# Rework of the closing stage of the MLP down projection: squares, gain, row norm, residual add and store of the output rows

A Trainium2 kernel in Tile, reviewed for correctness before it was run.

## The reference

~~~python
import math
import jax
import jax.numpy as jnp
from jax import lax
import numpy as np
D_MODEL = 1024
BATCH = 1
SEQ = 1024
DEPTH = 1
HYENA_WIDTH = D_MODEL // 2
ATTN_WIDTH = D_MODEL - HYENA_WIDTH
ATTN_HEAD_DIM = 64
ATTN_HEADS = ATTN_WIDTH // (2 * ATTN_HEAD_DIM)
IN_WIDTH = 3 * HYENA_WIDTH + 3 * ATTN_WIDTH
FILTER_EMB_DIM = 33
FILTER_ORDER = 64
FILTER_TARGET = 1e-2
FILTER_FAST_DECAY_PCT = 0.3
FILTER_SLOW_DECAY_PCT = 1.5
D_FF = 4 * D_MODEL
ROPE_THETA = 10000.0
Q_BLOCK = 128
NORM_EPS = 1e-6
SUBLN_EPS = 1e-5
kernel_name = 'hybrid_hyena_diffattn_encoder_block'
F32 = jnp.float32
def rms_norm(x, gain, eps=NORM_EPS):
    xf = x.astype(F32)
    y = xf * lax.rsqrt(jnp.mean(xf * xf, axis=-1, keepdims=True) + eps)
    return (y * gain.astype(F32)).astype(x.dtype)
def short_conv_centred(u, w, b):
    L = u.shape[1]
    up = jnp.pad(u, ((0, 0), (1, 1), (0, 0)))
    return up[:, 0:L] * w[0] + up[:, 1:L + 1] * w[1] + up[:, 2:L + 2] * w[2] + b
def hyena_positional_features(L):
    bands = (FILTER_EMB_DIM - 1) // 2
    t = jnp.linspace(0.0, 1.0, L, dtype=F32)[:, None]
    w = (2.0 * math.pi / L) * jnp.arange(L, dtype=F32)[:, None]
    f = jnp.linspace(1e-4, bands - 1, bands, dtype=F32)[None, :]
    fw = f * w
    return jnp.concatenate([t, jnp.cos(fw), -jnp.sin(fw)], axis=-1)
def hyena_decay_window(L):
    t = jnp.linspace(0.0, 1.0, L, dtype=F32)[:, None]
    max_decay = math.log(FILTER_TARGET) / FILTER_FAST_DECAY_PCT
    min_decay = math.log(FILTER_TARGET) / FILTER_SLOW_DECAY_PCT
    deltas = jnp.linspace(min_decay, max_decay, HYENA_WIDTH, dtype=F32)[None, :]
    return jnp.exp(-t * jnp.abs(deltas))
def implicit_filters(z, decay, w1, b1, w2, b2, w3, b3, w4, freq):
    freq = freq.astype(F32)
    h = jnp.sin(freq * (z @ w1.astype(F32) + b1.astype(F32)))
    h = jnp.sin(freq * (h @ w2.astype(F32) + b2.astype(F32)))
    h = jnp.sin(freq * (h @ w3.astype(F32) + b3.astype(F32)))
    h = (h @ w4.astype(F32)).reshape(z.shape[0], 2, HYENA_WIDTH)
    h = h * decay[:, None, :]
    return h[:, 0], h[:, 1]
def fft_conv(u, h):
    L = u.shape[1]
    n = 2 * L
    uf = jnp.fft.rfft(u, n=n, axis=1)
    hf = jnp.fft.rfft(h, n=n, axis=0)
    return jnp.fft.irfft(uf * hf[None], n=n, axis=1)[:, :L]
def bidirectional_long_conv(u, h_fwd, h_bwd, bias):
    u32 = u.astype(F32)
    y_fwd = fft_conv(u32, h_fwd)
    y_bwd = jnp.flip(fft_conv(jnp.flip(u32, axis=1), h_bwd), axis=1)
    return y_fwd + y_bwd + u32 * bias.astype(F32)
def hyena_mixer(u, conv_w, conv_b, h_fwd, h_bwd, filt_bias):
    u = short_conv_centred(u, conv_w, conv_b)
    x0, x1, v = jnp.split(u, 3, axis=-1)
    y = bidirectional_long_conv(v * x1, h_fwd, h_bwd, filt_bias)
    return (y * x0.astype(F32)).astype(u.dtype)
def rope_tables(L):
    inv = ROPE_THETA ** (-jnp.arange(0, ATTN_HEAD_DIM, 2, dtype=F32) / ATTN_HEAD_DIM)
    ang = jnp.arange(L, dtype=F32)[:, None] * inv[None, :]
    ang = jnp.concatenate([ang, ang], axis=-1)
    return jnp.cos(ang), jnp.sin(ang)
def apply_rope(x, cos, sin):
    x = x.astype(F32)
    x1, x2 = jnp.split(x, 2, axis=-1)
    rot = jnp.concatenate([-x2, x1], axis=-1)
    return x * cos[None, :, None, None, :] + rot * sin[None, :, None, None, :]
def differential_attention(q, k, v, lam):
    B, S = q.shape[0], q.shape[1]
    nb = S // Q_BLOCK
    qb = q.reshape(B, nb, Q_BLOCK, ATTN_HEADS, 2, ATTN_HEAD_DIM).transpose(1, 0, 3, 4, 2, 5)
    kt = k.transpose(0, 2, 3, 1, 4)
    vt = v.astype(F32).transpose(0, 2, 1, 3)
    def block(q_blk):
        s = jnp.einsum('bhcqd,bhcsd->bhcqs', q_blk, kt)
        p = jax.nn.softmax(s, axis=-1)
        w = p[:, :, 0] - lam * p[:, :, 1]
        return jnp.einsum('bhqs,bhse->bhqe', w, vt)
    o = lax.map(block, qb)
    return o.transpose(1, 0, 3, 2, 4).reshape(B, S, ATTN_HEADS, 2 * ATTN_HEAD_DIM)
def setup_inputs(seed: int = 0) -> dict:
    key = jax.random.key(seed)
    ks = jax.random.split(key, 32)
    def nrm(k, shape, std):
        return std * jax.random.normal(k, shape, F32)
    def gain(k, n):
        return 1.0 + nrm(k, (DEPTH, n), 0.01)
    return {
        'x': jax.random.normal(ks[0], (BATCH, SEQ, D_MODEL), F32),
        'attn_pre_gain': gain(ks[1], D_MODEL),
        'attn_post_gain': gain(ks[2], D_MODEL),
        'w_in': nrm(ks[3], (DEPTH, D_MODEL, IN_WIDTH), D_MODEL ** -0.5),
        'conv_w': nrm(ks[4], (DEPTH, 3, 3 * HYENA_WIDTH), 3 ** -0.5),
        'conv_b': nrm(ks[5], (DEPTH, 3 * HYENA_WIDTH), 0.02),
        'filt_w1': nrm(ks[6], (DEPTH, FILTER_EMB_DIM, FILTER_ORDER), FILTER_EMB_DIM ** -0.5),
        'filt_b1': nrm(ks[7], (DEPTH, FILTER_ORDER), 0.1),
        'filt_w2': nrm(ks[8], (DEPTH, FILTER_ORDER, FILTER_ORDER), FILTER_ORDER ** -0.5),
        'filt_b2': nrm(ks[9], (DEPTH, FILTER_ORDER), 0.1),
        'filt_w3': nrm(ks[10], (DEPTH, FILTER_ORDER, FILTER_ORDER), FILTER_ORDER ** -0.5),
        'filt_b3': nrm(ks[11], (DEPTH, FILTER_ORDER), 0.1),
        'filt_w4': nrm(ks[12], (DEPTH, FILTER_ORDER, 2 * HYENA_WIDTH), 0.02),
        'filt_freq': 1.0 + nrm(ks[13], (DEPTH, FILTER_ORDER), 0.01),
        'filt_bias': nrm(ks[14], (DEPTH, HYENA_WIDTH), 1.0),
        'lam_q1': nrm(ks[15], (DEPTH, ATTN_HEAD_DIM), 0.1),
        'lam_k1': nrm(ks[16], (DEPTH, ATTN_HEAD_DIM), 0.1),
        'lam_q2': nrm(ks[17], (DEPTH, ATTN_HEAD_DIM), 0.1),
        'lam_k2': nrm(ks[18], (DEPTH, ATTN_HEAD_DIM), 0.1),
        'subln_gain': gain(ks[19], 2 * ATTN_HEAD_DIM),
        'w_out': nrm(ks[20], (DEPTH, HYENA_WIDTH + ATTN_WIDTH, D_MODEL), (HYENA_WIDTH + ATTN_WIDTH) ** -0.5),
        'mlp_pre_gain': gain(ks[21], D_MODEL),
        'mlp_post_gain': gain(ks[22], D_MODEL),
        'w_up': nrm(ks[23], (DEPTH, D_MODEL, D_FF), D_MODEL ** -0.5),
        'w_down': nrm(ks[24], (DEPTH, D_FF, D_MODEL), D_FF ** -0.5),
    }
def reference(x, attn_pre_gain, attn_post_gain, w_in, conv_w, conv_b, filt_w1, filt_b1, filt_w2, filt_b2,
              filt_w3, filt_b3, filt_w4, filt_freq, filt_bias, lam_q1, lam_k1, lam_q2, lam_k2, subln_gain,
              w_out, mlp_pre_gain, mlp_post_gain, w_up, w_down):
    B, S, _ = x.shape
    z = hyena_positional_features(S)
    decay = hyena_decay_window(S)
    cos, sin = rope_tables(S)
    scale = ATTN_HEAD_DIM ** -0.5
    for l in range(DEPTH):
        h = rms_norm(x, attn_pre_gain[l])
        proj = h @ w_in[l]
        u_hy = proj[..., :3 * HYENA_WIDTH]
        q, k, v = jnp.split(proj[..., 3 * HYENA_WIDTH:], 3, axis=-1)
        h_fwd, h_bwd = implicit_filters(z, decay, filt_w1[l], filt_b1[l], filt_w2[l], filt_b2[l],
                                        filt_w3[l], filt_b3[l], filt_w4[l], filt_freq[l])
        y_hy = hyena_mixer(u_hy, conv_w[l], conv_b[l], h_fwd, h_bwd, filt_bias[l])
        q = apply_rope(q.reshape(B, S, ATTN_HEADS, 2, ATTN_HEAD_DIM), cos, sin) * scale
        k = apply_rope(k.reshape(B, S, ATTN_HEADS, 2, ATTN_HEAD_DIM), cos, sin)
        v = v.reshape(B, S, ATTN_HEADS, 2 * ATTN_HEAD_DIM)
        lam_init = 0.8 - 0.6 * math.exp(-0.3 * l)
        lam = (jnp.exp(jnp.sum(lam_q1[l].astype(F32) * lam_k1[l].astype(F32)))
               - jnp.exp(jnp.sum(lam_q2[l].astype(F32) * lam_k2[l].astype(F32))) + lam_init)
        o = differential_attention(q, k, v, lam)
        o = rms_norm(o, subln_gain[l], SUBLN_EPS) * (1.0 - lam_init)
        y_attn = o.reshape(B, S, ATTN_WIDTH).astype(x.dtype)
        mix = jnp.concatenate([y_hy, y_attn], axis=-1) @ w_out[l]
        x = x + rms_norm(mix, attn_post_gain[l])
        h = rms_norm(x, mlp_pre_gain[l])
        y = jnp.square(jax.nn.relu(h @ w_up[l])) @ w_down[l]
        x = x + rms_norm(y, mlp_post_gain[l])
    return x
_first_inputs = setup_inputs
def setup_inputs(seed=0):
    import zlib
    import numpy as np
    out = dict(_first_inputs(seed))
    spreads = {}
    factors = {'attn_pre_gain': 10.722,
     'attn_post_gain': 38.949,
     'filt_freq': 8.0,
     'lam_k1': 21.609,
     'lam_k2': 37.626,
     'subln_gain': 64.0,
     'mlp_pre_gain': 52.516,
     'mlp_post_gain': 61.947,
     'conv_b': 5.595,
     'lam_q1': 5.043,
     'lam_q2': 3.303}
    for name, (base, spread) in spreads.items():
        noise = np.random.default_rng([zlib.crc32(name.encode()), seed]).standard_normal(out[name].shape)
        drawn = base * np.exp(spread * noise) if base else spread * noise
        out[name] = jnp.asarray(drawn.astype(out[name].dtype))
    for name, factor in factors.items():
        out[name] = (out[name] * factor).astype(out[name].dtype)
    return out
_narrow_inputs = setup_inputs
def setup_inputs(seed=0):
    out = dict(_narrow_inputs(seed))
    wider = {'attn_post_gain': 5.67,
     'lam_k2': 12.0,
     'subln_gain': 12.0,
     'mlp_pre_gain': 6.35,
     'mlp_post_gain': 7.49}
    for name, times in wider.items():
        mean = out[name].mean()
        out[name] = (mean + times * (out[name] - mean)).astype(out[name].dtype)
    return out
_drawn_inputs = setup_inputs
def setup_inputs(seed=0):
    import zlib
    import numpy as np
    out = dict(_drawn_inputs(seed))
    spreads = {}
    factors = {'lam_k2': 8.0, 'subln_gain': 8.0, 'conv_b': 2.673}
    for name, (base, spread) in spreads.items():
        noise = np.random.default_rng([zlib.crc32(name.encode()), seed]).standard_normal(out[name].shape)
        drawn = base * np.exp(spread * noise) if base else spread * noise
        out[name] = jnp.asarray(drawn.astype(out[name].dtype))
    for name, factor in factors.items():
        out[name] = (out[name] * factor).astype(out[name].dtype)
    return out
~~~

## The kernel before

This version passed the check below.

Parts that the change does not touch are left out, as marked.

~~~python
import math
import concourse.bass as bass
import concourse.tile as tile
from concourse import mybir
from concourse.masks import make_identity
from concourse._compat import with_exitstack
F32 = mybir.dt.float32
F32R = mybir.dt.float32r
I32 = mybir.dt.int32
AF = mybir.ActivationFunctionType
ALU = mybir.AluOpType
AX = mybir.AxisListType
PSUM = bass.MemoryType.PSUM
P = 128
D = 1024
L = 1024
KT = D // P
HW = 512
NH = 4
DH = 64
NF = 32
EPS = 1e-6
SUB_EPS = 1e-5
ORDER = (4, 8, "mlp", 5, 9, "s0", 6, 10, "s1", 7, 11)
LAG = 2
LAG2 = 4
CONV_LAG = 8.0
EHS = "PV"
EWG = ("VPPVVVVVV", "PPVVVVVVV")
EWU = ("V" * 9, "V" * 9)
EUV = "VPVPVPVV"
ELV = "PP"
EIV = "PPP"
EYC = "AP"
EWO = "PP"
EWL = "AV"
WL = 5
PSTEP = (11, 12, 15, 16, 19, 20, 23, 24)
VSTEP = (0, 1, 2, 3, 4, 5, 6, 7)
WSTEP = (25, 26, 27, 28, 29, 31, 32, 33)
NB = (1, 3)
LAGW = 2
SPL = (2, 1)
LDI = 3
STK = 3
TAIL = ((0, 0, (0, 1)), (1, 0, (2, 3)), (2, 0, (4, 5)), (3, 0, (6,)), (4, 1, (0, 1, 2, 3)), (5, 0, (7,)), (5, 1, (4, 5, 6, 7)))
LASTCUT = ((0, 512), (512, 256), (768, 256))
ET = mybir.EngineType
MAN = {ET.PE, ET.DVE, ET.Activation}
HALF = math.sqrt(0.5)
LAM_INIT = 0.8 - 0.6 * math.exp(0.0)
MAGIC = 12582912.0
PI_LO = 3.1415925
# ... lines 54 to 57 left out
def encoder_block(ctx, tc, a, out):
# ... lines 59 to 61 left out
    V = nc.vector
    G = nc.gpsimd
    cp = ctx.enter_context(tc.tile_pool(name="cp", bufs=1))
    sm = ctx.enter_context(tc.tile_pool(name="sm", bufs=4))
    S = ctx.enter_context(tc.tile_pool(name="S", bufs=1))
    ps = ctx.enter_context(tc.tile_pool(name="ps", bufs=1, space=PSUM))
    turn = [0]
    NBUF = {"A": 32, "B": 12, "W": 6, "T": 8, "U": 6}
    def slot(tag, shape, dt, name):
        return S.tile(shape, dt, tag=tag, bufs=NBUF[tag], name=name)
    def bank(name, tag=None):
# ... lines 73 to 75 left out
        return ps.tile([P, 512], F32, tag=tag, bufs=2 if tag == "t" else 1, name=name)
    def bank2(name):
        return ps.tile([P, 1024], F32, tag="b2", bufs=2, name=name)
    def f32(t):
        return t.bitcast(F32)
    def rsqrt(v, n, name):
        r = sm.tile([P, n], F32, tag=f"rs_r{n}", bufs=2, name=name + "_r")
        h = sm.tile([P, n], F32, tag=f"rs_h{n}", bufs=2, name=name + "_h")
        t = sm.tile([P, n], F32, tag=f"rs_t{n}", bufs=2, name=name + "_t")
# ... lines 85 to 96 left out
    def mean_rstd(ssq, n, name):
        v = sm.tile([P, n], F32, tag="rs_v", name=name + "_v")
        r = sm.tile([P, n], F32, tag="rs_r", name=name + "_r")
        t = sm.tile([P, n], F32, tag="rs_t", name=name + "_t")
# ... lines 101 to 117 left out
    eps_t = cp.tile([P, 1], F32, name="eps_t")
    V.memset(eps_t, EPS)
    warm = cp.tile([P, 1], F32, name="warm")
    act(out=warm, in_=eps_t, func=AF.Sqrt)
    ident = cp.tile([P, P], F32, name="ident")
    make_identity(nc, ident)
    ones = cp.tile([P, 1], F32, name="ones")
# ... lines 125 to 145 left out
    cols = cp.tile([P, 64], F32, name="cols")
    sub8 = cp.tile([P, 1], F32, name="sub8")
    gcols = cp.tile([P, 8], F32, name="gcols")
# ... lines 149 to 207 left out
    ssq = cp.tile([P, 8], F32, name="ssq")
# ... lines 209 to 216 left out
    def norm1_t(hf, k):
        tp = bank(f"n1t{hf}_{k}")
        for i in range(4):
            nc.tensor.transpose(out=tp[:, i * P:(i + 1) * P], in_=xn[4 * hf + i][:, k * P:(k + 1) * P], identity=ident)
        hi = slot("A", [P, 512], F32R, f"hT{k}_{hf}_0")
        lo = slot("A", [P, 512], F32R, f"hT{k}_{hf}_1")
        act(out=hi, in_=tp, func=AF.Identity, scale=pre_gain(k))
        V.scalar_tensor_tensor(out=lo, in0=tp, scalar=pre_gain(k), in1=f32(hi), op0=ALU.mult, op1=ALU.subtract)
        hT[k][0][hf], hT[k][1][hf] = hi, lo
    with tc.manual_schedule(engines=MAN | {ET.Pool}):
# ... lines 227 to 281 left out
    def load_fwd():
        for j in range(4):
            t = slot("B", [P, 2, 2, 2, P], F32R, f"fw{j}")
            G.dma_start(out=t.rearrange("p a b c k -> p (a b c k)"), in_=a["c_fwd"][j])
            fwd.append(t)
    SLOT = [((0, 2, 1, 3)[j % 4], j // 4) for j in range(8)]
    def dft(pt, col, j, cs, rhs):
        for n, (s, o) in enumerate(((0, 0), (0, 1), (1, 0))):
            mm(out=pt[:, col:col + 256], lhsT=fwd[j // 2][:, j % 2, cs, s, :], rhs=rhs(j, o), start=(n == 0), stop=(n == 2))
    RE, IM = slice(0, 256), slice(256, 512)
    ADD, SUB, MUL = ALU.add, ALU.subtract, ALU.mult
# ... lines 293 to 307 left out
    def eight(direct, crossed, nm, E):
# ... lines 309 to 353 left out
        oo = pairs(f"oo{nm}")
        V.scalar_tensor_tensor(out=oo[:, 0, RE], in0=cr1[0], scalar=-1.0, in1=a1[:, RE], op0=MUL, op1=SUB)
        tt(E[8], oo[:, 0, IM], cr1[1], a1[:, IM], SUB)
        tt(E[8], oo[:, 1, RE], a1[:, RE], cr1[0], SUB)
        tt(E[8], oo[:, 1, IM], a1[:, IM], cr1[1], ADD)
        ny = pairs(f"ny{nm}")
        for n, sg in enumerate((-HALF, HALF)):
            V.scalar_tensor_tensor(out=ny[:, n, :], in0=oo[:, n, :], scalar=sg, in1=ey[:, n, :], op0=MUL, op1=ADD)
        for n, sg in enumerate((HALF, -HALF)):
            V.scalar_tensor_tensor(out=ey[:, n, :], in0=oo[:, n, :], scalar=sg, in1=ey[:, n, :], op0=MUL, op1=ADD)
        yield ny, ey
    def filter_mlp():
# ... lines 366 to 394 left out
        ws = [cp.tile([P, 2, HW], F32R, tag=f"gb{s + 1}", name=f"ws{s}") for s in range(2)]
        rounded("A", ws[0], wsd)
        less("P", ws[1], wsd, ws[0])
        hs = [sm.tile([P, 512], F32R, tag="gr", bufs=2, name=f"h3{g}") for g in range(2)]
        hl = slot("B", [P, 512], F32R, "h3l")
        for g in range(2):
            own, other = slice(64 * g, 64 * g + 64), slice(64 - 64 * g, 128 - 64 * g)
            act(out=hs[g][own], in_=h[own], func=AF.Copy)
            V.tensor_tensor(out=hl[own], in0=h[own], in1=f32(hs[g][own]), op=ALU.subtract)
            G.dma_start(out=hs[g][other], in_=hl[own])
        return hs, ws
    def filter_spectrum(hf):
        dec = []
        for i in range(2):
            t = slot("T", [P, 4, 256], F32, f"dec{hf}_{i}")
            nc.sync.dma_start(out=t, in_=a["c_decay"][4 * i:4 * i + 4, :, hf * 256:hf * 256 + 256].rearrange("t p c -> p t c"))
            dec.append(t)
        fb = slot("T", [1, 256], F32, f"fb{hf}")
        nc.sync.dma_start(out=fb, in_=a["filt_bias"][:, hf * 256:hf * 256 + 256])
        hsd = [[slot("B", [P, 2, 2, 256], F32R, f"hsd{hf}_{j}_{s}") for s in range(2)] for j in range(4)]
        for i in range(8):
            g, n0 = i // 4, (i % 4) * P
            pt = bank(f"hsp{hf}_{i}")
            own = slice(64 * g, 64 * g + 64)
            ptv = pt.rearrange("p (s c) -> p s c", s=2)
            mm(out=ptv, lhsT=hs3[g][:, n0:n0 + P], rhs=ws4[0][:, :, hf * 256:hf * 256 + 256], start=True, stop=False)
# ... lines 421 to 427 left out
            act(out=hsd[j][0][:, rt], in_=t, func=AF.Copy)
            less(EHS[i % len(EHS)], hsd[j][1][:, rt], t, hsd[j][0][:, rt])
        nm = f"g{hf}"
        def product(cs):
# ... lines 432 to 443 left out
    def conv_unit(hf, uv):
        c0, nm = hf * 256, f"u{hf}"
        bk, cp_ = {}, {}
        def fetch(j, copy=None):
# ... lines 448 to 450 left out
            if copy:
                cp_[j] = sm.tile([P, 512], F32, tag="gr", bufs=2, name=f"{copy}{j}{nm}")
# ... lines 453 to 460 left out
        def filters(kt):
            out = []
            for m in range(2):
                g = slot("T", [P, 2, 2, 256], F32, f"G{m}{nm}{kt}")
                nc.sync.dma_start(out=g.rearrange("p s c n -> p s (c n)"), in_=g_dram[hf][2 * kt + m])
                out.append(g)
            return out
        fetch(4, "ce")
# ... lines 469 to 510 left out
        oo = pairs(f"oo{nm}")
        V.scalar_tensor_tensor(out=oo[:, 0, RE], in0=cr1[0], scalar=-1.0, in1=a1[:, RE], op0=MUL, op1=SUB)
        yield T256
        tt("V", oo[:, 0, IM], cr1[1], a1[:, IM], SUB)
# ... lines 515 to 520 left out
        for o_, sgs in ((ny, (-HALF, HALF)), (ey, (HALF, -HALF))):
            for n, sg in enumerate(sgs):
                V.scalar_tensor_tensor(out=o_[:, n, :], in0=oo[:, n, :], scalar=sg, in1=ey[:, n, :], op0=MUL, op1=ADD)
                yield T512
        yield from unit_product(1, hf, (ny, ey), gs)
# ... lines 526 to 564 left out
    for step in ORDER:
        if step == "mlp":
            hs3, ws4 = filter_mlp()
        elif step in ("s0", "s1"):
            if not fwd:
                load_fwd()
            filter_spectrum(int(step[1]))
        else:
            convs[step] = short_conv(step, "U", f"sc{step}")
            if step >= 8:
                x1c = convs[step - 4]
                V.tensor_tensor(out=x1c, in0=x1c, in1=convs[step], op=ALU.mult)
                uvT.append(x1c)
    uv = [[slot("B", [P, 2, HW], F32R, f"uv{j}_{s}") for s in range(2)] for j in range(4)]
    def turn_uv():
        order = (4, 0, 6, 2, 5, 1, 7, 3)
        tps = {}
        def turn(j):
            tp = tps[j] = bank(f"uvt{j}")
            for c in range(4):
                nc.tensor.transpose(out=tp[:, c * P:(c + 1) * P], in_=uvT[c][:, j * P:(j + 1) * P], identity=ident)
            act(out=uv[SLOT[j][0]][0][:, SLOT[j][1], :], in_=tp, func=AF.Copy)
        turn(order[0])
        for n, j in enumerate(order):
            if n + 1 < 8:
                turn(order[n + 1])
# ... lines 591 to 594 left out
    rope = [cp.tile([P, L], F32, tag=f"gb{i + 1}", name=f"rope{i}") for i in range(2)]
    for i in range(2):
        nc.sync.dma_start(out=rope[i], in_=a["c_rope"][i])
    def turned_by(t, out, pt, table):
        if t == 0:
            V.scalar_tensor_tensor(out=out, in0=pt, scalar=DH ** -0.5, in1=table, op0=MUL, op1=MUL)
        else:
            V.tensor_tensor(out=out, in0=pt, in1=table, op=MUL)
    x0_dram = [tc.dram_tile([P, L], F32, name=f"x0d{c}") for c in range(4)]
    dft_done = [-1]
    clock = {"PE": 0.0, "DVE": CONV_LAG}
    beside = []
    def step_pe(us):
        clock["PE"] += us
        while beside and clock["DVE"] < clock["PE"]:
            try:
                clock["DVE"] += next(beside[0])
            except StopIteration:
                beside.pop(0)
    def vector(us):
        clock["DVE"] = max(clock["DVE"], clock["PE"]) + us
# ... lines 616 to 629 left out
    def rotary_b(t, pr, pb, ac, as_):
# ... lines 631 to 634 left out
        vector(4 * T1024)
        for z, (x_, y_, op) in enumerate(((ac, bs, SUB), (bc, as_, ADD))):
            tt("V", x_, x_, y_, op)
            hi, lo = y_.bitcast(F32R), x_.bitcast(F32R)
            act(out=hi, in_=x_, func=AF.Copy)
            tt("P", lo, x_, y_, SUB)
            for s_, half in enumerate((hi, lo)):
                (nc.scalar, nc.gpsimd)[s_].dma_start(
                    out=qk_dram[t][2 * pr:2 * pr + 2, :, s_, 32 * z:32 * z + 32, :].rearrange("h c j l -> (h c) j l"), in_=f32(half))
    with tc.manual_schedule(engines=MAN):
# ... lines 645 to 658 left out
        pair_split(raws[todo[0]], *todo[0], 1)
        for n, (t, pr) in enumerate(todo):
            pa = stream(("qk", t, pr, 0), {0: [lambda: next_raw(n + 1)]})
            ab_ = rotary_a(t, pr, pa)
# ... lines 663 to 668 left out
        for c in range(4):
# ... lines 670 to 672 left out
            nc.sync.dma_start(out=x0_dram[c], in_=o)
        while beside:
            step_pe(1.0)
    vv = {}
    def v_weights(pr):
        ws = []
        for kh in range(2):
            nm = f"wv{pr}{kh}"
            raw = slot("B", [P, 4, 256], F32, nm + "_raw")
            nc.sync.dma_start(out=raw, in_=a["w_in"][0].rearrange("(k p) n -> p k n", p=P)[:, 4 * kh:4 * kh + 4, 2560 + pr * 256:2816 + pr * 256])
            ws.append(col_split_as(raw, nm, "B", [P, 4, 256], ELV[pr]))
        return ws
    def v_tile(pr, ws, i, pt, col):
# ... lines 686 to 692 left out
    def v_out(pr, i, n, pt):
        if (pr, i // 4) not in vv:
            vv[pr, i // 4] = slot("B", [P, 4, 256], F32, f"v{pr}{i // 4}")
        act(out=vv[pr, i // 4][:, i % 4:i % 4 + n, :].rearrange("p i e -> p (i e)"), in_=pt[:, 0:256 * n], func=AF.Copy)
    wv = [v_weights(0)]
    for i in range(0, 8, 2):
# ... lines 699 to 701 left out
        v_out(0, i, 2, pt)
    wv.append(v_weights(1))
    ycat = [[[None, None] for _ in range(2)] for _ in range(8)]
    def ycat_tile(c):
# ... lines 706 to 725 left out
    def inverse_split(j, hf):
# ... lines 727 to 738 left out
        else:
            sm_, df_ = (IM, RE) if j == 1 else (RE, IM)
            sd = sm.tile([P, 512], F32, tag="gr", bufs=2, name=f"sd{j}{hf}")
# ... lines 742 to 744 left out
            if j == 1:
                V.scalar_tensor_tensor(out=q, in0=sd, scalar=HALF, in1=ra, op0=MUL, op1=ADD)
                yield
                V.scalar_tensor_tensor(out=ra, in0=sd, scalar=-HALF, in1=ra, op0=MUL, op1=ADD)
            else:
                for z, sg in ((RE, -HALF), (IM, HALF)):
                    V.scalar_tensor_tensor(out=q[:, z], in0=sd[:, z], scalar=sg, in1=ra[:, z], op0=MUL, op1=ADD)
                    V.scalar_tensor_tensor(out=ra[:, z], in0=sd[:, z], scalar=-sg, in1=ra[:, z], op0=MUL, op1=ADD)
                    yield
    def inverse(j, hf):
# ... lines 755 to 773 left out
    lamv = slot("B", [P, 4, DH], F32, "lamv")
    for n, nm in enumerate(("lam_q1", "lam_k1", "lam_q2", "lam_k2")):
        nc.sync.dma_start(out=lamv[:, n, :], in_=a[nm].broadcast_to([P, DH]))
    lsum = cp.tile([P, 2], F32, name="lsum")
# ... lines 778 to 781 left out
    lexp = cp.tile([P, 2], F32, name="lexp")
    act(out=lexp, in_=lsum, func=AF.Exp)
    nlam = cp.tile([P, 1], F32, name="nlam")
# ... lines 785 to 799 left out
    def score(n):
        hd, qt = divmod(n, 8)
        nm = f"{hd}_{qt}"
        if qt == 0:
            soft[hd, "r0"] = sm.tile([P, 8], F32, tag="r0s", name=f"r0s{hd}")
        soft["m", n] = sm.tile([P, 2], F32, tag="nmax", name="nm" + nm)
        soft["r", n] = sm.tile([P, 2], F32, tag="r1", name="r1" + nm)
        soft["s", n] = [bank2(f"s{e}_{nm}") for e in range(2)]
        qs = slice(qt * P, qt * P + P)
        halves = [slice(kh * 512, kh * 512 + 512) for kh in range(2)]
        for e in range(2):
            for z, part in enumerate("Kk"):
                for ks in halves:
                    mm(out=soft["s", n][e][:, ks], lhsT=stacks[hd, "Q", e][:, qs], rhs=stacks[hd, part, e][:, ks],
                       start=(z == 0), stop=(z == 1))
    def exponential(n, e):
# ... lines 816 to 819 left out
        act(out=pc, in_=soft["s", n][e], func=AF.Exp, bias=nmax[:, e:e + 1],
            accum_out=soft[hd, "r0"][:, qt:qt + 1] if e == 0 else soft["r", n][:, 0:1])
        soft["p", n, e] = pc
    def reciprocal(n):
# ... lines 824 to 842 left out
    def values(n):
        h, i = divmod(n, 4)
        hd = h // 2
        if i == 0:
            soft["ov", h] = bank(f"o{h}", "o")
            if h % 2 == 0:
                soft["ss", hd] = sm.tile([P, 8], F32, tag="oss", name=f"oss{hd}")
        wt = soft["wt", n]
        for k in range(KT):
            mm(out=soft["ov", h][:, i * P:(i + 1) * P], lhsT=wt[:, k // 4, (k % 4) * P:(k % 4) * P + P],
               rhs=vv[hd // 2, k // 4][:, k % 4, (hd % 2) * P:(hd % 2) * P + P], start=(k == 0), stop=(k == 7))
    def values_out(n):
        h, i = divmod(n, 4)
        if i == 0:
            soft["o", h] = slot("B", [P, 2, 512], F32, f"os{h}")
        osb, op = soft["o", h], soft["ov", h]
        act(out=osb[:, 1, i * P:(i + 1) * P], in_=op[:, i * P:(i + 1) * P], func=AF.Square,
            accum_out=soft["ss", h // 2][:, 4 * (h % 2) + i:4 * (h % 2) + i + 1])
        if i == 3:
            act(out=osb[:, 0, :], in_=op, func=AF.Copy)
    def norm_scale(hd, hfs):
        n, c0 = 4 * len(hfs), 4 * hfs[0]
        v = sm.tile([P, n], F32, tag=f"rs_v{n}", bufs=2, name=f"vsl{hd}{c0}")
        r0s = soft[hd, "r0"][:, c0:c0 + n]
# ... lines 867 to 869 left out
        yield
        r = yield from rsqrt(v, n, f"sl{hd}{c0}")
        for z, hf in enumerate(hfs):
            osb = soft["o", 2 * hd + hf]
            V.tensor_tensor(out=osb[:, 1, :].rearrange("p (i e) -> p i e", i=4),
                            in0=osb[:, 0, :].rearrange("p (i e) -> p i e", i=4),
                            in1=r[:, 4 * z:4 * z + 4].rearrange("p (i o) -> p i o", o=1).broadcast_to([P, 4, P]),
                            op=ALU.mult)
            if z + 1 < len(hfs):
                yield
    def norm_t(h):
        tp = soft["ot", h] = bank(f"ot{h}", "x")
        for i in range(4):
            nc.tensor.transpose(out=tp[:, i * P:(i + 1) * P], in_=soft["o", h][:, 1, i * P:(i + 1) * P], identity=ident)
    def norm_hi(h):
        hd, hf = divmod(h, 2)
        if hf == 0:
            ycat_tile(4 + hd)
        act(out=ycat[4 + hd][hf][0], in_=soft["ot", h], func=AF.Copy, scale=sub8)
    def norm_lo(h):
        yd = ycat[4 + h // 2][h % 2]
        V.scalar_tensor_tensor(out=yd[1], in0=soft["ot", h], scalar=sub8, in1=f32(yd[0]), op0=MUL, op1=SUB)
    wo = {}
    def out_weights(k, eng):
# ... lines 894 to 896 left out
        for h_ in range(2):
            sl = slice(h_ * 512, h_ * 512 + 512)
            raw = sm.tile([P, 512], F32, tag="gr", bufs=2, name=f"wo_raw{k}{h_}")
            nc.sync.dma_start(out=raw, in_=a["w_out"][0, k * P:(k + 1) * P, sl])
            rounded(eng[0], hi[:, sl], raw)
            less(eng[1], lo[:, sl], raw, hi[:, sl])
    pieces = [(j, hf) for j in range(4) for hf in range(2)]
    load_stacks(0)
    NQ = 8 * NH
    mixed = {}
    def out_product(i, cs):
        hf, q0 = i // 4, (i % 4) * P
        if i not in mixed:
            mixed[i] = bank2(f"mix{i}")
        for c in cs:
            for n, (s, o) in enumerate(((0, 0), (0, 1), (1, 0))):
                for mh in range(2):
                    sl = slice(mh * 512, mh * 512 + 512)
                    mm(out=mixed[i][:, sl], lhsT=ycat[c][hf][s][:, q0:q0 + P], rhs=wo[c][o][:, sl],
                       start=(c == 0 and n == 0), stop=(c == 7 and n == 2))
    plan = {}
    slow = {}
    def at(n, fn, *args):
        plan.setdefault(n, []).append((fn, args))
    def run(n, *fns):
        for fn, args in plan.get(n, ()):
# ... lines 923 to 933 left out
    def finish(fn, *args):
        for _ in slow.pop((fn, args), ()):
            pass
    halves = {}
# ... lines 938 to 940 left out
    def second_half(j, hf):
        for _ in halves.pop((j, hf)):
            pass
    def v_second(i):
# ... lines 945 to 948 left out
    def out_tile(c):
        ycat_tile(c)
    for i, n in enumerate(VSTEP):
        at(n, v_second, i)
        at(n, v_second_out, i)
# ... lines 954 to 962 left out
    for h in range(2 * NH):
# ... lines 964 to 966 left out
        if hf == hfs[0]:
            at(b + NB[0], start, norm_scale, hd, hfs)
            at(b + NB[1] - 1, finish, norm_scale, hd, hfs)
        b += hf * (len(hfs) - 1)
        at(b + NB[1], norm_t, h)
        at(b + NB[1], norm_hi, h)
        at(b + NB[1] + 1, norm_lo, h)
    for k, n in enumerate(WSTEP):
        at(n, out_weights, k, EWO if k < WL else EWL)
    for n, i, cs in TAIL:
# ... lines 977 to 1014 left out
    gb1 = cp.tile([P, D], F32, tag="gb1", name="gb1")
    nc.sync.dma_start(out=gb1, in_=a["attn_post_gain"].broadcast_to([P, D]))
    gb2 = cp.tile([P, D], F32, tag="gb2", name="gb2")
    nc.sync.dma_start(out=gb2, in_=a["mlp_pre_gain"].broadcast_to([P, D]))
    SINGLE = ("tt", "ox")
    x1_dram = [tc.dram_tile([P, D], F32, name=f"x1d{i}") for i in range(8)]
    h2T = [None] * 8
    res, junks, turned = {}, {}, {}
    def post_load(i):
        xt = slot("T", [P, D], F32, f"xr{i}")
        nc.sync.dma_start(out=xt, in_=xv[i])
        res[i] = (xt, slot("B", [P, D], F32, f"mt{i}"), sm.tile([P, 2], F32, tag="sq", name=f"sq{i}"))
    def post_square(i):
        xt, t, sq = res[i]
        junk = sm.tile([P, D], mybir.dt.bfloat16, tag="gr", bufs=2, name=f"ms{i}")
        junks[i] = junk
        act(out=junk, in_=mixed[i], func=AF.Square, accum_out=sq[:, 0:1])
        V.tensor_tensor(out=t, in0=mixed[i], in1=gb1, op=ALU.mult)
        r = mean_rstd(sq[:, 0:1], 1, f"pn{i}")
        V.scalar_tensor_tensor(out=xt, in0=t, scalar=r, in1=xt, op0=ALU.mult, op1=ALU.add)
        nc.sync.dma_start(out=x1_dram[i], in_=xt)
    def post_norm(i):
        xt, t, sq = res[i]
        act(out=junks[i], in_=xt, func=AF.Square, accum_out=sq[:, 1:2])
        V.tensor_tensor(out=t, in0=xt, in1=gb2, op=ALU.mult)
        r = mean_rstd(sq[:, 1:2], 1, f"n2{i}")
        V.tensor_scalar(out=t, in0=t, scalar1=r, scalar2=None, op0=ALU.mult)
    def norm2_t(i):
# ... lines 1043 to 1053 left out
    XB = {}
    XF = {}
# ... lines 1056 to 1060 left out
    def norm2_split(i):
        q = slice((i % 4) * P, (i % 4) * P + P)
        if i < 4:
            for g in range(2):
# ... lines 1065 to 1074 left out
        b12 = sm.tile([P, 512], F32, tag="gr", bufs=2, name=f"b12{i}")
# ... lines 1076 to 1098 left out
    NP = NF // 2
    EARLY = 6
    gd = [tc.dram_tile([P, L], F32, name=f"gu{f}") for f in range(NF)]
    SG = 8
    gsd = {p: tc.dram_tile([P, 3, 512], F32, name=f"gs{p}") for p in range(SG, NP)}
    XOF = {1: "B11", 2: "B21", 3: "B22", 4: "T4", 5: "T1", 6: "T2", 7: "T3"}
    WOF = {1: "A11", 2: "A12", 3: "S4", 4: "A22", 5: "S1", 6: "S2", 7: "S3"}
    WTAG = {"A11": "W", "A12": "W", "A22": "W", "S1": "B", "S2": "B", "S3": "B", "S4": "T"}
# ... lines 1107 to 1121 left out
    def up_raws(p):
        uraw[p] = []
        for z in range(2):
            raw = slot("U", [P, 4, 256], F32, f"wur{p}{z}")
            nc.sync.dma_start(out=raw, in_=a["w_up"][0].rearrange("(k p) n -> p k n", p=P)[:, 4 * z:4 * z + 4, p * 256:p * 256 + 256])
            uraw[p].append(raw)
    def block(p, n):
        return uraw[p][int(n[2]) - 1][:, :, (int(n[1]) - 1) * P:int(n[1]) * P]
    def piece(p, n):
        t = slot("W" if n == "S4" and p < 2 else WTAG[n], [P, 2, 4, P], F32R, f"w{n}_{p}")
# ... lines 1132 to 1138 left out
    OVER = {"S1": "A22", "S3": "A21", "S2": "A11", "S4": "A12"}
# ... lines 1140 to 1151 left out
    def product(p, m, out):
        w, x = wp[p, WOF[m]], XB[XOF[m]]
        for k in range(4):
            for n, (s_, o) in enumerate(((0, 0), (0, 1), (1, 0))):
                mm(out=out, lhsT=w[s_][:, k, :], rhs=x[o][k],
                   start=(m in (1, 2, 5) and k == 0 and n == 0), stop=(k == 3 and n == 2), skip_group_check=m in (3, 4, 6, 7))
    def squared(c):
        V.scalar_tensor_tensor(out=c, in0=c, scalar=0.0, in1=c, op0=ALU.max, op1=ALU.mult)
    def store(f, t, h=None):
        sl = slice(0, L) if h is None else slice(512 * h, 512 * h + 512)
        nc.gpsimd.dma_start(out=gd[f][:, sl], in_=t)
    def xbank(p):
        if p in (4, 5):
            if p not in xb2:
                xb2[p] = bank(f"ux{p}", "t")
            return xb2[p]
        q, half = (p % 2, p // 2) if p < 4 else (p, 0)
        if q not in xb2:
            xb2[q] = bank2(f"ux{q}")
        return xb2[q][:, 512 * half:512 * half + 512]
    def early_sum(p):
        if p >= 4:
            if p not in early:
                early[p] = sm.tile([P, 512], F32, tag="gr", bufs=2, name=f"gc{p}")
            return early[p]
        if p // 2 not in early:
            early[p // 2] = cp.tile([P, 2, 512], F32, tag=f"gb{p // 2 + 1}", name=f"gc{p // 2}")
        return early[p // 2][:, p % 2, :]
    def rows1(p):
        if p not in gts:
            gts[p] = [slot("U", [P, 2, 512], F32, f"ga{p}"), None]
        return gts[p][0]
    def rows2(p):
        if gts[p][1] is None:
            gts[p][1] = cp.tile([P, 2, 512], F32, tag=f"gb{p % 2 + 1}", name=f"gb_{p}")
# ... lines 1187 to 1211 left out
    def m4(p):
        product(p, 4, xbank(p))
        c = rows2(p)[:, 0, :]
        act(out=c, in_=xbank(p), func=AF.Relu)
        V.tensor_tensor(out=c, in0=xbank(p), in1=c, op=MUL)
        store(2 * p + 1, rows2(p).rearrange("p h n -> p (h n)"))
    def m3(p):
# ... lines 1219 to 1239 left out
    PC = 4
    NCH = NP // PC
    SEQ = [(c, m) for c in range(NCH) for m in ((1, 2, 6, 5, 3, 7, 4) if c == NCH - 1 else (1, 2, 6, 5, 7, 3, 4))]
    DOF = {1: ("A11", "B11"), 2: ("A12", "B21"), 3: ("S4", "B22"), 4: ("A22", "T4"), 5: ("S1", "T1"), 6: ("S2", "T2"), 7: ("S3", "T3")}
    SUMS = {0: (("S1", "A21", ADD, "A22", None), ("S2", "S1", SUB, "A11", None),
# ... lines 1245 to 1248 left out
    ACC = {1: "C11", 2: "C11", 6: "C12", 3: "C12", 5: "C22", 7: "C22", 4: "C21"}
    blk, dp, acc, dbank = {}, {}, {}, {}
    def down_raws(p, z):
        far = z == 1 and p % PC >= 2
# ... lines 1253 to 1259 left out
    def load_sums(p, ns):
        if p >= SG:
            for n in ns:
                nm = ("S1", "S2", "S4")[n]
                t = blk[p, nm] = slot("A", [P, 512], F32, f"d{nm}{p}")
                nc.sync.dma_start(out=t, in_=gsd[p][:, n, :])
    def down_sums(p, n):
        for to, x, op, y, over in SUMS.get(n, ()):
            if to[0] == "S" and p >= SG:
                continue
            out_ = blk[p, over] if over else slot("A", [P, 512], F32, f"d{to}{p}")
            V.tensor_tensor(out=out_, in0=blk[p, x], in1=blk[p, y], op=op)
            blk[p, to] = out_
    def down_split(p, m):
        for nm, tag in zip(DOF[m], "TB"):
            t = slot(tag, [P, 2, 512], F32R, f"dp{nm}{p}")
            dp[p, nm] = t[:, 0, :], t[:, 1, :]
            act(out=t[:, 0, :], in_=blk[p, nm], func=AF.Copy)
            less("V", t[:, 1, :], blk[p, nm], t[:, 0, :])
    def down_bank(c, m, tp):
        if m in (1, 4, 6, 7):
            if (c, "x", tp) not in dbank:
                dbank[c, "x", tp] = bank(f"dx{c}{tp}", "ttox"[tp])
            return dbank[c, "x", tp]
        k = "y" if m == 2 else "z"
        if (c, k, tp % 2) not in dbank:
            dbank[c, k, tp % 2] = bank2(f"d{k}{c}{tp % 2}")
        return dbank[c, k, tp % 2][:, 512 * (tp // 2):512 * (tp // 2) + 512]
    def down_mm(c, m, j, tp):
        p = PC * c + j
        g, w = (dp[p, n] for n in DOF[m])
        for n, (s_, o) in enumerate(((0, 0), (0, 1), (1, 0))):
            mm(out=down_bank(c, m, tp), lhsT=g[s_][:, tp * P:tp * P + P], rhs=w[o],
               start=(m in (1, 2, 5) and j == 0 and n == 0), stop=(j == PC - 1 and n == 2), skip_group_check=m in (3, 4, 6, 7))
    def down_out(c, m, tp):
        nm = ACC[m]
        first = (nm, tp) not in acc
        if first:
            acc[nm, tp] = slot("A", [P, 512], F32, f"ya{nm}{tp}")
        y = acc[nm, tp]
        if first:
            nc.scalar.copy(out=y, in_=down_bank(c, m, tp))
        else:
            V.tensor_tensor(out=y, in0=down_bank(c, m, tp), in1=y, op=ADD)
        if c == NCH - 1 and m in (3, 7, 4):
            if m == 3:
                half_out(tp, 0, acc["C11", tp])
            half_out(tp + (0 if m == 3 else 4), int(nm[2]) - 1, y)
    fin, whole = {}, []
    def half_out(i, mh, y):
        first = i not in fin
        if first:
            xt = slot("W", [P, D], F32, f"xo{i}")
            nc.sync.dma_start(out=xt, in_=x1_dram[i])
            fin[i] = xt, slot("U", [P, D], F32, f"ot{i}"), sm.tile([P, 4], F32, tag="sq", name=f"so{i}")
        xt, t, sq = fin[i]
        sl = slice(mh * 512, mh * 512 + 512)
        junk = sm.tile([P, 512], F32, tag="gr", bufs=2, name=f"os_{i}{mh}")
        act(out=junk, in_=y, func=AF.Square, accum_out=sq[:, mh:mh + 1])
        V.tensor_tensor(out=t[:, sl], in0=y, in1=gb3[:, sl], op=MUL)
        if not first:
            whole.append(i)
    def rows_out():
        for i in whole:
            xt, t, sq = fin[i]
            V.tensor_tensor(out=sq[:, 2:3], in0=sq[:, 0:1], in1=sq[:, 1:2], op=ADD)
            r = mean_rstd(sq[:, 2:3], 1, f"on{i}")
            for h in range(2):
                s2 = slice(h * 512, h * 512 + 512)
                V.scalar_tensor_tensor(out=xt[:, s2], in0=t[:, s2], scalar=r, in1=xt[:, s2], op0=MUL, op1=ADD)
                nc.sync.dma_start(out=ov[i][:, s2], in_=xt[:, s2])
        whole.clear()
    with tc.manual_schedule(engines=MAN | {ET.Pool}):
        fr = {}
        for i in range(8):
            post_load(i)
            if i not in mixed:
                out_product(i, range(KT))
            if i == 4:
                fr[0] = first_weights(0, "B")
            if i == 6:
                fr[1] = first_weights(1, "B")
            if i == 7:
                for p in (2, 3):
                    fr[p] = first_weights(p, "W")
                fr[4] = first_weights(4, "B")
                up_raws(0)
                fr[5] = first_weights(5, "B")
                first_split(1, fr[1], "A")
            back = range(2) if i == 2 else (i - 1,) if i > 2 else ()
            for b in back:
                norm2_t(b)
            post_square(i)
            if i == 7:
                norm2_split(6)
            post_norm(i)
            if i < 7:
                for b in back:
                    norm2_split(b)
            if i == 5:
                first_split(0, fr[0], "B")
        up_raws(1)
        m1(0)
        first_split(2, fr[2], "W", "V")
        m2(0)
        m1(1)
        norm2_t(7)
        norm2_split(7)
        m2(1)
        first_split(3, fr[3], "W", "V")
        m1(2)
        x_second()
        m2(2)
        first_split(4, fr[4], "B", "V")
        x_split("T1")
        m1(3)
        m2(3)
# ... lines 1377 to 1430 left out
        for p in range(EARLY, NP):
# ... lines 1432 to 1434 left out
            m1(p)
            if not more:
                for z in range(2):
                    for j in range(PC):
# ... lines 1439 to 1450 left out
            row_sums(p - 1)
            split(p, "S4")
            m6(p)
            if more:
                direct(p + 1, "A11")
            else:
                down_split(0, 1)
            m5(p)
            if more:
                direct(p + 1, "A12")
            else:
                down_split(1, 1)
            m7(p)
            if more:
                direct(p + 1, "A22")
                sums(p + 1)
        down_split(2, 1)
        m3(NP - 1)
        down_split(3, 1)
        m4(NP - 1)
        row_sums(NP - 1)
    gb3 = cp.tile([P, D], F32, tag="gb1", name="gb3")
    nc.sync.dma_start(out=gb3, in_=a["mlp_post_gain"].broadcast_to([P, D]))
    with tc.manual_schedule(engines=MAN):
        for n, (c, m) in enumerate(SEQ):
            idx = n % 7
            wide = c == NCH - 1 and idx >= 3
            for j in range(PC):
                if wide:
                    for j2 in range(PC):
                        down_mm(c, m, j2, j)
                else:
                    for tp in range(4):
                        down_mm(c, m, j, tp)
                if n + 1 < len(SEQ):
                    c2, m2_ = SEQ[n + 1]
                    down_split(PC * c2 + j, m2_)
                    down_sums(PC * c + j, idx)
                    if c + 1 < NCH and idx in (3, 5):
                        down_raws(PC * c + PC + j, (idx - 3) // 2)
                        if idx == 5:
                            load_sums(PC * c + PC + j, (0, 1))
                    if idx == 0:
                        load_sums(PC * c + j, (2,))
                if wide:
                    rows_out()
                    down_out(c, m, j)
            if not wide:
                for tp in range(4):
                    down_out(c, m, tp)
        rows_out()
def _round12(x):
    import numpy as np
    u = np.ascontiguousarray(x, np.float32).view(np.uint32).astype(np.uint64)
    u = (u + 0x7FF + ((u >> 12) & 1)) & ~np.uint64(0xFFF)
    return u.astype(np.uint32).view(np.float32)
def _constants():
    import numpy as np
    f4 = np.float32
    tau = (8 * np.arange(P)[None, :] + np.arange(8)[:, None]).reshape(-1)
    th = 2.0 * np.pi / 2048.0
    kk = np.arange(P)
    def parts(m):
        hi = _round12(m)
        return np.stack([hi, _round12(m - hi.astype(np.float64))])
    fwd = np.zeros((4, P, 2, 2, 2, P), f4)
    for j in range(8):
        ang = th * np.outer(8 * np.arange(P) + j, kk + 0.5)
        for cs, m in enumerate((np.cos(ang), np.sin(ang))):
            fwd[j // 2, :, j % 2, cs] = parts(m).transpose(1, 0, 2)
    inv = np.zeros((4, P, 2, 2, P), f4)
    for j in range(8):
        ang = th * np.outer(kk + 0.5, 8 * np.arange(P) + j)
        for cs, m in enumerate((np.cos(ang), np.sin(ang))):
            inv[j % 4, :, j // 4, cs] = m
    bands = 16
    t = np.linspace(0.0, 1.0, L, dtype=f4)[:, None]
    w = f4(2.0 * math.pi / L) * np.arange(L, dtype=f4)[:, None]
    f = np.linspace(1e-4, bands - 1, bands, dtype=f4)[None, :]
    fw = (f * w).astype(f4)
    z = np.concatenate([t, np.cos(fw), -np.sin(fw)], axis=-1).astype(f4)[tau]
    zt = np.zeros((P, 512), f4)
    zt[0:33] = z[0:512].T
    zt[64:97] = z[512:1024].T
    max_decay = math.log(1e-2) / 0.3
    min_decay = math.log(1e-2) / 1.5
    deltas = np.linspace(min_decay, max_decay, HW, dtype=f4)[None, :]
    dec = np.exp(-t * np.abs(deltas)).astype(f4)[tau].reshape(8, P, HW)
    invf = (f4(10000.0) ** (-np.arange(0, DH, 2, dtype=f4) / f4(DH))).astype(f4)
    ang = (np.arange(L, dtype=f4)[:, None] * invf[None, :]).astype(f4)[tau].T
    co, si = np.cos(ang), np.sin(ang)
    rope = np.stack([np.concatenate([co] * 4), np.concatenate([si] * 4)]).astype(f4)
    return {"c_fwd": fwd.reshape(4, P, 1024), "c_inv": inv.reshape(4, P, 512), "c_z": zt,
            "c_decay": dec, "c_rope": rope}
_INS = ["x", "attn_pre_gain", "attn_post_gain", "w_in", "conv_w", "conv_b", "filt_w1", "filt_b1", "filt_w2", "filt_b2",
        "filt_w3", "filt_b3", "filt_w4", "filt_freq", "filt_bias", "lam_q1", "lam_k1", "lam_q2", "lam_k2", "subln_gain",
        "w_out", "mlp_pre_gain", "mlp_post_gain", "w_up", "w_down"]
def kernel(**inputs):
# ... lines 1549 to 1555 left out
    for name, v in host.items():
        arrays[f"in_{name}_dram"] = v
        args[name] = nc.dram_tensor(f"in_{name}_dram", v.shape, mybir.dt.from_np(v.dtype), kind="ExternalInput").ap()
    out = nc.dram_tensor("out_0_dram", (1, L, D), F32, kind="ExternalOutput").ap()
# ... lines 1560 to 1564 left out
~~~

## The change

The last chunk of the down projection should finish with less work behind the final matmuls. Squares of the finished C11 half-rows now start during product 5. The gain is multiplied into the accumulator in place, so no separate product tile is needed. The row norms are taken for pairs of row tiles, with rows 6 and 7 alone at the end. The fetches of residual rows 0–3 are issued earlier in the code, and the eight rows use slots of two tags.

~~~diff
--- before.py
+++ after.py
@@ -1301,35 +1301,38 @@
             nc.scalar.copy(out=y, in_=down_bank(c, m, tp))
         else:
             V.tensor_tensor(out=y, in0=down_bank(c, m, tp), in1=y, op=ADD)
         if c == NCH - 1 and m in (3, 7, 4):
-            if m == 3:
-                half_out(tp, 0, acc["C11", tp])
-            half_out(tp + (0 if m == 3 else 4), int(nm[2]) - 1, y)
-    fin, whole = {}, []
-    def half_out(i, mh, y):
-        first = i not in fin
-        if first:
-            xt = slot("W", [P, D], F32, f"xo{i}")
-            nc.sync.dma_start(out=xt, in_=x1_dram[i])
-            fin[i] = xt, slot("U", [P, D], F32, f"ot{i}"), sm.tile([P, 4], F32, tag="sq", name=f"so{i}")
-        xt, t, sq = fin[i]
-        sl = slice(mh * 512, mh * 512 + 512)
-        junk = sm.tile([P, 512], F32, tag="gr", bufs=2, name=f"os_{i}{mh}")
-        act(out=junk, in_=y, func=AF.Square, accum_out=sq[:, mh:mh + 1])
-        V.tensor_tensor(out=t[:, sl], in0=y, in1=gb3[:, sl], op=MUL)
-        if not first:
-            whole.append(i)
-    def rows_out():
-        for i in whole:
-            xt, t, sq = fin[i]
-            V.tensor_tensor(out=sq[:, 2:3], in0=sq[:, 0:1], in1=sq[:, 1:2], op=ADD)
-            r = mean_rstd(sq[:, 2:3], 1, f"on{i}")
+            squares.append((tp + (0 if m == 3 else 4), int(nm[2]) - 1, y))
+    GROUP = {0: (0, 1), 1: (0, 1), 2: (2, 3), 3: (2, 3), 4: (4, 5), 5: (4, 5), 6: (6,), 7: (7,)}
+    sqs, xfin, done = {}, {}, {}
+    squares, gains = [], []
+    def square_halves():
+        while squares:
+            i, mh, y = squares.pop(0)
+            g = GROUP[i]
+            if g not in sqs:
+                sqs[g] = sqs[(6,)][:, :, 1:2] if i == 7 else sm.tile([P, 2, 2], F32, tag="sq", name=f"so{i}")
+            if i not in xfin:
+                xfin[i] = slot("WU"[i // 4], [P, D], F32, f"xo{i}")
+                nc.sync.dma_start(out=xfin[i], in_=x1_dram[i])
+            junk = sm.tile([P, 512], F32, tag="gr", bufs=2, name=f"os_{i}{mh}")
+            act(out=junk, in_=y, func=AF.Square, accum_out=sqs[g][:, mh, i - g[0]:i - g[0] + 1])
+            gains.append((i, mh, y))
+    def gain_halves():
+        while gains:
+            i, mh, y = gains.pop(0)
+            V.tensor_tensor(out=y, in0=y, in1=gb3[:, mh * 512:mh * 512 + 512], op=MUL)
+            done[i, mh] = y
+    def rows_out(g):
+        n, sq = len(g), sqs[g]
+        V.tensor_tensor(out=sq[:, 0, 0:n], in0=sq[:, 0, 0:n], in1=sq[:, 1, 0:n], op=ADD)
+        r = mean_rstd(sq[:, 0, 0:n], n, f"on{g[0]}")
+        for z, i in enumerate(g):
             for h in range(2):
                 s2 = slice(h * 512, h * 512 + 512)
-                V.scalar_tensor_tensor(out=xt[:, s2], in0=t[:, s2], scalar=r, in1=xt[:, s2], op0=MUL, op1=ADD)
-                nc.sync.dma_start(out=ov[i][:, s2], in_=xt[:, s2])
-        whole.clear()
+                V.scalar_tensor_tensor(out=xfin[i][:, s2], in0=done[i, h], scalar=r[:, z:z + 1], in1=xfin[i][:, s2], op0=MUL, op1=ADD)
+                nc.sync.dma_start(out=ov[i][:, s2], in_=xfin[i][:, s2])
     with tc.manual_schedule(engines=MAN | {ET.Pool}):
         fr = {}
         for i in range(8):
             post_load(i)
@@ -1492,14 +1495,21 @@
                             load_sums(PC * c + PC + j, (0, 1))
                     if idx == 0:
                         load_sums(PC * c + j, (2,))
                 if wide:
-                    rows_out()
+                    if m == 5:
+                        squares.append((j, 0, acc["C11", j]))
+                    square_halves()
                     down_out(c, m, j)
+                    gain_halves()
+                    if m == 4:
+                        rows_out(((0, 1), (2, 3), (4, 5), (6,))[j])
             if not wide:
                 for tp in range(4):
                     down_out(c, m, tp)
-        rows_out()
+        square_halves()
+        gain_halves()
+        rows_out((7,))
 def _round12(x):
     import numpy as np
     u = np.ascontiguousarray(x, np.float32).view(np.uint32).astype(np.uint64)
     u = (u + 0x7FF + ((u >> 12) & 1)) & ~np.uint64(0xFFF)
~~~

## The check

The check is the build for the chip, then a run in the instruction-level simulator with its race detector on. The run must end, and the outputs must be finite and agree with the reference within bounds. The ways it can end:

A. it passes
B. a data race: two accesses to the same memory (SBUF, PSUM or DRAM) that nothing orders, a PSUM bank conflict among them
C. a semaphore race: a wait that different increments can meet, or an increment or clear that is not ordered with a wait and can change what the wait sees
D. deadlock or hang: instructions wait on each other for ever, whether the build finds the cycle, the simulator stops, or the run times out
E. NaN or inf turns up in an output or on the way
F. wrong values: finite, but they differ from the reference by more than the check allows
G. a read of memory that was never written or still holds another tile's data, or an access out of bounds
H. the build refuses the kernel: no space, an operand or instruction that the hardware rules do not allow, or a check of the builder such as low-precision accumulation
I. the chip stops the program with an error

## The review, before the run

**Order of the final halves.** In the last chunk the products run 1, 2, 6, 5, 3, 7, 4, and `wide` covers 5, 3, 7 and 4.
- C11 takes products 1 and 2 only, so it is final when `squares.append((j, 0, acc["C11", j]))` runs in product 5.
- C12 is final at product 3, C22 at 7 and C21 at 4. `int(nm[2]) - 1` gives halves 1, 1 and 0.
- That makes 16 pairs `(i, mh)`, each queued once and popped once, so no gain is applied twice.

**Is `done` complete at each `rows_out`?** An entry queued by `down_out` at step j is squared and scaled at step j+1.
- (3,1) finishes at product 7, j=0. (7,1) finishes at product 4, j=0.
- In product 4, (4,0) finishes at j=1, (5,0) at j=2 and (6,0) at j=3.
- The calls for (0,1), (2,3), (4,5) and (6,) at j=0..3 therefore find all their halves. (7,0) is handled after the loop, before `rows_out((7,))`.

**Sums of squares.** Tag "sq" has four buffers from `sm`, and this stage makes four tiles: so0, so2, so4 and so6.
- Row 7 uses the view `sqs[(6,)][:, :, 1:2]`. Row 6 is first squared at product 7, j=3, and row 7 at product 4, j=0, so the key exists.
- Row 7 writes column 1, while `rows_out((6,))` touches only column 0. Every column read has been written for both halves.
- A [P,2,2] tile has the same four floats as the old [P,4].

**In-place gain.** `act(out=junk, in_=y, func=AF.Square, ...)` reads `y` on ScalarE and `V.tensor_tensor(out=y, in0=y, ...)` overwrites it. Tile orders this write after the read. No later `down_out` touches that accumulator, because each half is queued only after its last add.

**Slots of "A".** The accumulators now live until `rows_out`, which is the main new pressure. All 16 are already alive through the middle chunks, beside the blocks, loaded sums and next chunk's loads, within 32 slots. The last chunk loads no next chunk and allocates no new accumulators. Early release of C11 was therefore not needed for space.

**Slots of "W" and "U".** `xfin` takes four tiles of "W" (rows 0–3) and four of "U" (rows 4–7), out of six each. The old code put eight tiles through each tag.
- A "W" fetch issued in product 5 may wait for chunk 3's blocks. Their last reads are in `down_split` and `down_sums`, which end in product 7.
- The first consumer of `xfin` is `rows_out` in product 4, later in the DVE order. No "W" or "U" tile is first written after these, so no cycle forms.

**Other buffers.** `junk` in "gr" is written and never read, as before. PSUM banks, `start` flags and the order of the matmuls are unchanged. `gb3` is loaded before the block and only read.

**Stores.** Each half of `xfin` is written by DVE and then read by its own output DMA. `x1_dram` was written in the post-norm stage, and Tile tracks the dependency.

**Numerics.** The result is still (y·gain)·r + x, with r from the two half sums over the same row. Pairing changes the width of the small tiles, and `r[:, z:z+1]` picks the right column.

**Least trusted place.** `mean_rstd` is now called with n=2, and most of its body is not shown. It builds all its tiles as `[P, n]` and takes n as a parameter. Its r tile has four buffers for five calls in program order, and each r is released by its row's adds. Next is the longer life of the "A" tiles, with the exact `SUMS` table partly hidden.

Chances: A 91%, B 1%, C 0.5%, D 3%, E 0.5%, F 1.5%, G 1%, H 1.3%, I 0.2%.

Forecast: A

## The result

The version passed the check. It also gave the right result on a Trainium2 chip.

## An earlier try

An earlier version of this change deadlocked:

~~~text
DeadlockException: Deadlock detected!
Tile xo6_10663 (needed by I-10664, InstDMACopy from kernel.py::1317) is waiting for a slot of tag 'W' of pool 'S' (bufs=6); all of that tag's slots are held by xo0_10405, xo1_10431, xo2_10457, xo3_10482, xo4_10614, xo5_10638.
Tile so7_10681 (needed by I-10685, InstActivation from kernel.py::1319) is waiting for a slot of tag 'sq' of pool 'sm' (bufs=4); all of that tag's slots are held by so0_10404, so2_10456, so4_10613, so6_10662.
If the tiles on a line above must be live at the same time, raise bufs= for their tag or give some of them another tag.
  line 1571, in kernel: with tile.TileContext(nc, schedule_with_timeline_sim=True) as tc:
~~~

From that version to this one:

~~~diff
--- before.py
+++ after.py
@@ -1305,21 +1305,21 @@
             squares.append((tp + (0 if m == 3 else 4), int(nm[2]) - 1, y))
     GROUP = {0: (0, 1), 1: (0, 1), 2: (2, 3), 3: (2, 3), 4: (4, 5), 5: (4, 5), 6: (6,), 7: (7,)}
     sqs, xfin, done = {}, {}, {}
     squares, gains = [], []
     def square_halves():
         while squares:
             i, mh, y = squares.pop(0)
             g = GROUP[i]
             if g not in sqs:
-                sqs[g] = sm.tile([P, 2, 2], F32, tag="sq", name=f"so{i}")
+                sqs[g] = sqs[(6,)][:, :, 1:2] if i == 7 else sm.tile([P, 2, 2], F32, tag="sq", name=f"so{i}")
             if i not in xfin:
-                xfin[i] = slot("W", [P, D], F32, f"xo{i}")
+                xfin[i] = slot("WU"[i // 4], [P, D], F32, f"xo{i}")
                 nc.sync.dma_start(out=xfin[i], in_=x1_dram[i])
             junk = sm.tile([P, 512], F32, tag="gr", bufs=2, name=f"os_{i}{mh}")
             act(out=junk, in_=y, func=AF.Square, accum_out=sqs[g][:, mh, i - g[0]:i - g[0] + 1])
             gains.append((i, mh, y))
     def gain_halves():
         while gains:
             i, mh, y = gains.pop(0)
             V.tensor_tensor(out=y, in0=y, in1=gb3[:, mh * 512:mh * 512 + 512], op=MUL)
             done[i, mh] = y
@@ -1495,25 +1495,24 @@
                             load_sums(PC * c + PC + j, (0, 1))
                     if idx == 0:
                         load_sums(PC * c + j, (2,))
                 if wide:
                     if m == 5:
                         squares.append((j, 0, acc["C11", j]))
                     square_halves()
                     down_out(c, m, j)
                     gain_halves()
-                    if m == 4 and j < 3:
-                        rows_out(((0, 1), (2, 3), (4, 5))[j])
+                    if m == 4:
+                        rows_out(((0, 1), (2, 3), (4, 5), (6,))[j])
             if not wide:
                 for tp in range(4):
                     down_out(c, m, tp)
         square_halves()
-        rows_out((6,))
         gain_halves()
         rows_out((7,))
 def _round12(x):
     import numpy as np
     u = np.ascontiguousarray(x, np.float32).view(np.uint32).astype(np.uint64)
     u = (u + 0x7FF + ((u >> 12) & 1)) & ~np.uint64(0xFFF)
     return u.astype(np.uint32).view(np.float32)
 def _constants():
     import numpy as np
~~~

## Why

The change makes the residual rows, the "sq" tiles and the accumulators live longer. The riskiest places are therefore slots, and the earlier try decides which ones mattered.

**Slots of "sq".** The pool `sm` gives four buffers. Rows 0 and 1 share so0, rows 2 and 3 share so2, rows 4 and 5 share so4, and row 6 opens so6. Row 7 uses the view `sqs[(6,)][:, :, 1:2]`. With `i - g[0]` equal to 0 it writes column 1 of so6, and `rows_out((6,))` touches only column 0. Row 6 is first squared in product 7, j=3, and row 7 in product 4, j=0, so the key exists.

**What the earlier try shows.** There, row 7 asked for a fifth tile, so7. In code order the events of product 4, j=0 that matter here are these:
- `square_halves()` issues the Square of half (7,1) on ScalarE, which is the first write of so7.
- `gain_halves()` then runs `V.tensor_tensor(out=y, in0=y, ...)` on the same `y`. It must follow the Square, because it overwrites what the Square reads.
- `rows_out((0, 1))` comes last, and it holds the last use of so0.

The Square waits for a slot, and so0 is the first of the four that could be freed. Its release sits on VectorE behind the gain, since `MAN` keeps VectorE in code order. The gain waits for the Square, which closes the cycle. The tool names so0, so2, so4 and so6 as the holders.

**Slots of "W" and "U".** The earlier try put all eight `xo` tiles in "W", which has six slots. xo6 is first written in product 7, j=3. The first possible release, xo0's, comes later, after the store in `rows_out((0, 1))`. Nothing in that call reads xo6, and the sync engine is not in `MAN`. By the code, this wait looks like a result of the stall and not a cycle of its own. `slot("WU"[i // 4], ...)` now puts four tiles in each tag of six, so no `xo` tile waits for another.

**In-place gain.** Each accumulator must be final before it is squared and scaled. C11 takes products 1 and 2 and is queued in product 5. C12 ends at product 3, C22 at 7 and C21 at 4, and `down_out` queues each right after its last add. Queuing C12 at product 6 would have scaled a partial sum and then added to it, which gives wrong values.

**Completeness of each row.** A half queued by `down_out` at trip j is squared and scaled at the next trip; the C11 halves queued in product 5 are handled in the same trip. Halves (4,0), (5,0) and (6,0) are therefore done at j=1, 2 and 3 of product 4. The tuple indexed by `[j]` retires (0,1), (2,3), (4,5) and (6,) with every `done[i, h]` present. Retiring (4,5) one trip earlier would miss `done[5, 0]`.

**Slots of "A".** Accumulators now live until `rows_out`. All sixteen were already held through the middle chunks, beside loads for the next chunk. The last chunk has no such loads.

**Not settled.** The "sq" and "W" repairs arrived together with the move of `rows_out((6,))`. No run printed here has only one of them. That "W" alone would have passed is reasoning from the code, not run. Most of `mean_rstd` and `down_raws` is left out, so their tile use rests on the pass.

## On a chip

One thing to check for a chip is a missing wait between consecutive VectorE instructions: the Trainium skill, "VectorE: DVE Perf Modes", reports a [P, 1] statistic read stale by the next instruction on trn2 when no semaphore stands between them. `rows_out` takes `r[:, z:z + 1]` as a scalar operand after `mean_rstd` makes it. Tile places the waits and most of `mean_rstd` is left out, so the printed code does not show whether the two are adjacent or what wait stands between them. Here the stated chip run gave the right result.

## The review in hindsight

The forecast was right. The step that decided it was the count under the sums of squares: "this stage makes four tiles: so0, so2, so4 and so6", with row 7 as a view, together with four "W" and four "U" tiles out of six each. Tags "sq" and "W" are the two on which the earlier try stopped.

One real weakness is the ranking. The review named `mean_rstd` with n=2 as the least trusted place, while "sq" was exactly full, with four live tiles in four buffers.

It also noted that Tile orders the in-place gain after the Square. It did not add that this edge ties VectorE to ScalarE ahead of `rows_out`, so a fifth "sq" tile would have closed a cycle. Following that edge from `gain_halves()` to `rows_out` in product 4, j=0, would have shown how thin the margin was.

## What to carry to other kernels

When a change delays the retirement of rows or pairs them, count the live tiles of every tag at the widest trip, the tiny statistics tiles included. Then ask whether the release of the oldest tile lies behind an in-order instruction that itself waits for the new tile. An in-place update can add such an edge, because the writer must follow another engine's read of the same tile. When a deadlock report lists several waiting tiles, find the one that closes a cycle; the others may only be stuck behind it.
